# A change to a kernel

A Trainium2 kernel in raw Bass. Each change is traced through the code before it is run; then its result is given, and at the end why.

## The inputs

From the reference program:

~~~python
D_MODEL = 1024
BATCH = 1
SEQ = 512
DEPTH = 2
DN_HEADS = 8
DN_HEAD_DIM = 128
DN_WIDTH = DN_HEADS * DN_HEAD_DIM
DN_CONV = 4
DN_CHUNK = 64
SWA_Q_HEADS = 16
SWA_KV_HEADS = 2
SWA_HEAD_DIM = 64
SWA_GROUP = SWA_Q_HEADS // SWA_KV_HEADS
SWA_WIDTH = SWA_Q_HEADS * SWA_HEAD_DIM
SWA_KV_WIDTH = SWA_KV_HEADS * SWA_HEAD_DIM
WINDOW = 128
SWA_BLOCK = 128
ROPE_THETA = 500000.0
ROPE_DIM = SWA_HEAD_DIM // 4
D_FF = 2816
FFN_CONV = 3
EPS = 1e-6
IN_SIZES = (3 * DN_WIDTH, DN_WIDTH, DN_HEADS, DN_HEADS, SWA_WIDTH, SWA_KV_WIDTH, SWA_KV_WIDTH, D_MODEL, D_MODEL)
IN_TOTAL = 4 * DN_WIDTH + 2 * DN_HEADS + SWA_WIDTH + 2 * SWA_KV_WIDTH + 2 * D_MODEL
DEPTH_2 = 1
CHUNK = 64
LEFT_CHUNKS = 8
BAND_CHUNKS = LEFT_CHUNKS + 1
BAND = BAND_CHUNKS * CHUNK
N_HEADS = 8
HEAD_DIM = 64
ATTN_WIDTH = N_HEADS * HEAD_DIM
MAX_REL = 128
N_REL = CHUNK + MAX_REL
ATTN_SCALE = 1.0 / math.sqrt(HEAD_DIM)
NEG_INF = -1e30
SSM_WIDTH = 512
SSM_GROUP = 16
SSM_GROUPS = SSM_WIDTH // SSM_GROUP
def setup_inputs(seed=0):
    out = dict(first_inputs(seed))
    for name, value in second_inputs(seed + 1).items():
        if name != "x":
            out[name + "_2"] = value
    return out
def setup_inputs(seed=0):
    import zlib
    import numpy as np
    out = dict(_drawn_inputs(seed))
    spreads = {}
    factors = {'norm_mix': 4.42,
     'dn_norm': 6.836,
     'swa_q_norm': 8.0,
     'swa_k_norm': 8.0,
     'swa_sinks': 4.686,
     'norm_ffn': 2.903,
     'ffn_conv_b': 4.975,
     'norm_gain_2': 8.0,
     'rel_bias_2': 8.0,
     'ssm_a_re_2': 64.0,
     'ssm_a_im_2': 64.0,
     'ssm_log_dt_2': 64.0,
     'ssm_b_re_2': 64.0,
     'ssm_b_im_2': 64.0,
     'ssm_c_re_2': 64.0,
     'ssm_c_im_2': 64.0,
     'b_glu_2': 60.488,
     'gate_bias_2': 45.395,
     'final_gain_2': 7.925}
    for name, (base, spread) in spreads.items():
        noise = np.random.default_rng([zlib.crc32(name.encode()), seed]).standard_normal(out[name].shape)
        drawn = base * np.exp(spread * noise) if base else spread * noise
        out[name] = __import__('jax').numpy.asarray(drawn.astype(out[name].dtype))
    for name, factor in factors.items():
        out[name] = (out[name] * factor).astype(out[name].dtype)
    return out
~~~

## The kernel

This version passes the check below. Parts that the changes do not touch are left out, as marked.

~~~python
import math
from contextlib import ExitStack
import numpy as np
import concourse.bass as bass
from concourse import mybir
F32 = mybir.dt.float32
F32R = mybir.dt.float32r
I32 = mybir.dt.int32
ALU = mybir.AluOpType
ACT = mybir.ActivationFunctionType
AX_X = mybir.AxisListType.X
ds = bass.ds
P = 128
D, T, DEPTH = 1024, 512, 2
KD, TT = D // P, T // P
# ... lines 16 to 22 left out
GA_COL = SV_COL + 128
GB_COL = GA_COL + D
HD = 64
# ... lines 26 to 28 left out
MASKED = -1e30
AW = 512
NH2 = 8
N_REL = 192
NG, GC, NS = 32, 16, 64
ST = NG * NS // P
# ... lines 35 to 39 left out
LEVELS = (2, 4, 8, 16, 32, 64)
def constants():
    j, i = np.meshgrid(np.arange(P), np.arange(P), indexing="ij")
    parts = {
        "ident": (j == i),
        "ones": np.ones((P, P)),
        "block_ones": (j // HD == i // HD),
        "upto": (j <= i),
        "before": (j < i),
        "pair": (j % 2 == 0) & (i == j + 1),
    }
    for s in LEVELS:
        col = np.array([c for c in range(P) if (c // s) % 2 == 0])
        parts[f"level{s}"] = ((np.arange(P)[:, None] // s) == (col[None, :] // s + 1))
# ... lines 54 to 60 stand in the diff
    for o in range(P):
        if d[o] < half:
            swap[o + half, o] = -1
        elif d[o] < ROPE_DIM:
            swap[o - half, o] = 1
    parts["swap"] = swap
    inv = np.power(np.float32(ROPE_THETA), -np.arange(half, dtype=np.float32) / np.float32(half))
    parts["inv_freq"] = np.where(d < ROPE_DIM, inv[d % half], 0.0)[:, None]
    parts["half_pi"] = np.full((P, 1), math.pi / 2)
    parts["eps"] = np.full((P, 1), EPS)
    parity = (np.arange(P) // GC) % 2
    parts["parity"] = (parity[:, None] == (np.arange(P) // NS)[None, :])
    b_row = (np.arange(P) // NS)
    parts["b_parity"] = (b_row[:, None] == (np.arange(32) // GC)[None, :])
    parts["flip"] = (j + i == P - 1)
    parts["time"] = np.broadcast_to(np.arange(T), (P, T))
    at, n = {}, 0
    for name, a in parts.items():
        at[name] = (n, a.shape[1])
        n += a.shape[1]
    return np.ascontiguousarray(np.concatenate([a.astype(np.float32) for a in parts.values()], 1)), at
ADA, TM, SW, QKV, ADA_REST, Z, MERGE, WO, UP, DOWN, SLABS = 0, 8, 9, 14, 26, 42, 46, 62, 66, 88, 100
N_ADA, N_REST = TM - ADA, Z - ADA_REST
G_TM, G_SW, G_QKV, G_Z, G_MERGE, G_WO, G_UP, G_DOWN = 0, 2, 12, 36, 44, 76, 84, 128
RING = 2
BANKS = 4
# ... lines 87 to 89 left out
def build(nc, d, out):
    _, where = constants()
    n_const = where[SECOND][0]
    with ExitStack() as ctx:
# ... lines 94 to 96 left out
        def const(name):
            a, n = where[name]
            return cst[:, a:a + n]
        ident, ones = const("ident"), const("ones")
        x = sb("x", [P, KD, T])
        hh, hl = sb("hh", [P, KD, T], F32R), sb("hl", [P, KD, T], F32R)
        ring = sb("ring", [P, RING, 2048])
        kd = sb("kd", [P, 2, P + T])
        vs = sb("vs", [P, TT + 1, P])
        cos_t, sin_t = sb("cos_t", [P, T]), sb("sin_t", [P, T])
        pv = sb("pv", [P, 3 * P])
# ... lines 108 to 111 left out
        sink = sb("sink", [P, 16])
        at_arena = (nc.sbuf_base + 63) // 64 * 64
        split = nc.alloc_sbuf_tensor_at("split", [P, 60, T], F32R, offset=at_arena)
        big = nc.alloc_sbuf_tensor_at("big", [P, 32, T], F32, offset=at_arena)
        sq = nc.alloc_sbuf_tensor_at("sq", [P, KD, T], F32, offset=at_arena + 32 * 4 * T)
        wk = nc.alloc_sbuf_tensor_at("wk", [P, 20, T], F32, offset=at_arena + 40 * 4 * T)
        SPLIT_SQ, SPLIT_WK, SPLIT_W = 32, 40, 52
        ps = [ctx.enter_context(nc.psum_tensor(f"ps{b}", [P, T], F32)) for b in range(8)]
# ... lines 120 to 122 left out
        def over_heads(ap, n=4):
            return ap.unsqueeze(1).broadcast_to([P, n, ap.shape[1]])
# ... lines 125 to 130 left out
        def halves(pt, nk, w=P):
# ... lines 132 to 134 left out
        def products(landed, high_made, low_made, part_made, evacuated):
            def make_high(act, n, e, pt, nk=KD, i=0, step=0, per=0):
                if e == 0:
                    act.wait_ge(landed[n % RING], 16 * (n // RING + 1) + i * (16 * step // RING))
                if not isinstance(i, int) or pt + per * i >= 2:
                    act.wait_ge(part_made, pt - 1 + i * per)
                nc.scalar.activation(halves(pt, nk)[0], slot(n, nk)[:, :, e * P:(e + 1) * P], ACT.Copy).then_inc(high_made, 1)
            def make_low(eng, on, n, e, pt, nk=KD, i=0, per=0):
                eng.wait_ge(high_made, pt + 1 + i * per)
                on.tensor_tensor(halves(pt, nk)[1], slot(n, nk)[:, :, e * P:(e + 1) * P], halves(pt, nk)[0], ALU.subtract
                                 ).then_inc(low_made, 1)
            def run_ahead(make, first, count, pt0, work, nk, rounds, loop, started, ahead):
# ... lines 147 to 156 left out
                            make(ahead, t + 2 - count, pt0 + count * (rounds - 1) + t + 2, KD, 0, 0)
                        work(t, i)
                if not started:
                    one(0, 0)
                    one(1, 0)
                if rounds > 1:
                    with loop(0, rounds - 1) as i:
                        body(i, False)
                body(rounds - 1, True)
            def stage_high(act, first, count, pt0, work, nk=KD, rounds=1, started=False, ahead=None):
                def make(n, e, pt, k, i, per):
                    make_high(act, n, e, pt, k, i, per // 2, per)
                run_ahead(make, first, count, pt0, work, nk, rounds, act.Fori, started, ahead)
            def stage_low(eng, on, first, count, pt0, nk=KD, rounds=1, started=False, ahead=None):
# ... lines 171 to 187 stand in the diff
                return ins
            return make_high, make_low, stage_high, stage_low, gemm, by_token
        def merge_work(g0, part_made, evacuated, stage_high, first, nk, ahead):
            def on_act(act, m_sum, m_high, m_low, merged, bias):
                nc.scalar.sem_inc(m_low, 2)
                def work(t, i):
                    side, m, product = t // 4, t % 2, t // 2 % 2
                    if not product:
                        gt = g0 + t
                        act.wait_ge(part_made, gt + 1 + 8 * i)
                        act.wait_ge(m_low, 2 * i + m + 1)
                        nc.scalar.activation(wk[:, 8 + 2 * side + m, :], ps[gt % BANKS][:, :], ACT.Sigmoid,
                                             bias=bias(side, m, i)).then_inc(evacuated[gt % BANKS], 1)
# ... lines 201 to 205 left out
            def on_dve(dve, m_sum, m_high, m_low, merged):
                with dve.Fori(0, 4) as i:
                    for side in range(2):
                        for m in range(2):
                            gate, gt = g0 + 4 * side + m, g0 + 4 * side + 2 + m
                            a = wk[:, 8 + 2 * side + m, :]
                            dve.wait_ge(evacuated[gate % BANKS], gate // BANKS + 1 + 2 * i)
                            dve.wait_ge(part_made, gt + 1 + 8 * i)
                            nc.vector.tensor_tensor(a, a, ps[gt % BANKS][:, :], ALU.mult).then_inc(evacuated[gt % BANKS], 1)
                            if side:
                                dve.wait_ge(evacuated[gt % BANKS], gt // BANKS + 1 + 2 * i)
                                nc.vector.tensor_tensor(wk[:, 8 + m, :], wk[:, 8 + m, :], wk[:, 10 + m, :], ALU.add
                                                        ).then_inc(m_sum, 1)
                    for m in range(2):
                        dve.wait_ge(m_high, 2 * i + m + 1)
                        nc.vector.tensor_tensor(merged[1][:, ds(2 * i + m, 1), :], wk[:, 8 + m, :].unsqueeze(1),
                                                merged[0][:, ds(2 * i + m, 1), :], ALU.subtract).then_inc(m_low, 1)
            return on_act, on_dve
        def norm(sem, name, gains, shifts, whole=None):
            squared, summed, rs, scaled, high = (sem(name + s) for s in ("_squared", "_summed", "_rs", "_scaled", "_high"))
            dst = wk[:, 4:12, :] if whole is None else whole
            with nc.Block() as block:
                @block.tensor
                def _(pe):
                    for k in range(KD):
                        pe.wait_ge(squared, k + 1)
                        nc.tensor.matmul(ps[7][:, :], ones, wk[:, k % 2, :], start=(k == 0), stop=(k == KD - 1)
                                         ).then_inc(summed, 1)
                @block.scalar
                def _(act):
# ... lines 236 to 241 left out
                    nc.scalar.activation(wk[:, 2, :], ps[7][:, :], ACT.Ln, bias=eps, scale=1 / D).then_inc(rs, 1)
                    act.wait_ge(rs, 1)
                    nc.scalar.activation(wk[:, 3, :], wk[:, 2, :], ACT.Exp, scale=-0.5).then_inc(rs, 1)
                    if whole is None:
                        for k in range(KD):
                            act.wait_ge(scaled, k + 1)
                            nc.scalar.activation(hh[:, k, :], dst[:, k, :], ACT.Identity,
                                                 bias=0.0 if shifts is None else shifts[:, k:k + 1]).then_inc(high, 1)
                @block.vector
                def _(dve):
                    dve.wait_ge(rs, 2)
                    def low(k):
                        dve.wait_ge(high, k + 1)
# ... lines 255 to 267 left out
            def sem(name):
                s = st.enter_context(nc.semaphore(name))
                setup_sems.append(s.num)
                return s
# ... lines 272 to 281 left out
                def _(sp):
                    sp.dma_start(cst[:, 0:n_const], d["consts"][:, 0:n_const]).then_inc(cst_in, 16)
                    sp.dma_start(crow, d["c"].rearrange("a (k p) -> (a k) p", p=P)).then_inc(c_in, 16)
                    sp.dma_start(posi, d["positions"][0, :].partition_broadcast(P)).then_inc(pos_in, 16)
                    sp.dma_start(xt, d["x"][0].rearrange("(t p) c -> p t c", p=P)).then_inc(x_in, 16)
                @block.gpsimd
                def _(pool):
                    nc.gpsimd.memset(kd[:, :, 0:P], 0.0).then_inc(pads, 1)
                    nc.gpsimd.memset(vs[:, 0, :], 0.0).then_inc(pads, 1)
# ... lines 291 to 337 left out
        with ExitStack() as st:
            layer_sems = []
            def sem(name):
                s = st.enter_context(nc.semaphore(name))
                layer_sems.append(s.num)
                return s
# ... lines 344 to 346 left out
            high_made, low_made = sem("high_made"), sem("low_made")
            part_made = sem("part_made")
            evacuated = [sem(f"evacuated{b}") for b in range(BANKS)]
            make_high, make_low, stage_high, stage_low, gemm, by_token = products(
# ... lines 351 to 374 left out
            def load_slab(sp, l, n, i=0, step=0):
# ... lines 376 to 384 left out
                if n < TM or ADA_REST <= n < Z:
                    c0 = 256 * (n if n < TM else n - ADA_REST + N_ADA)
# ... lines 387 to 400 left out
                elif n < WO:
                    w, c0 = ((d["w_in"], GA_COL), (d["w_dn_out"], 0), (d["w_in"], GB_COL), (d["w_swa_out"], 0)
# ... lines 403 to 413 left out
            with nc.Fori(0, DEPTH) as l:
# ... lines 415 to 423 left out
                with nc.Block() as block:
                    @block.sync
                    def _(sp):
                        for n in range(RING):
                            load_slab(sp, l, n)
                        at = 0
# ... lines 430 to 474 left out
                    def _(act):
                        act.wait_ge(sink_in, 16)
                        act.wait_ge(gate_in, 32)
# ... lines 478 to 489 left out
                with nc.Block() as block:
                    @block.sync
                    def _(sp):
                        for n in range(TM + RING, QKV + RING):
                            load_slab(sp, l, n)
# ... lines 495 to 527 left out
                    def _(act):
# ... lines 529 to 545 left out
                        nc.scalar.activation(beta, ab[:, :, 8:16], ACT.Exp, scale=-1.0).then_inc(ab_act, 1)
                        act.wait_ge(ab_dve, 3)
                        nc.scalar.activation(tb, tb, ACT.Exp, scale=-1.0).then_inc(ab_act, 1)
                        act.wait_ge(ab_act, 3)
                        nc.scalar.activation(tb, tb, ACT.Ln, bias=1.0).then_inc(ab_act, 1)
# ... lines 551 to 559 left out
                        for j in range(NSW):
# ... lines 561 to 566 left out
                            act.wait_ge(part_made, G_SW + j + 1)
# ... lines 568 to 573 left out
                    def _(dve):
                        dve.wait_ge(tm_kept, 2)
                        nc.vector.tensor_tensor(ta, ab[:, :, 0:8], small[:, 8:16].unsqueeze(1).broadcast_to([P, TT, 8]),
                                                ALU.add).then_inc(ab_dve, 1)
# ... lines 578 to 582 left out
                        nc.vector.tensor_scalar(beta, beta, 1.0, None, ALU.add).then_inc(ab_dve, 1)
# ... lines 584 to 592 left out
                        def rope(j):
# ... lines 594 to 600 left out
                            nc.vector.tensor_tensor(dst, wk[:, 6 + j % 2, :], wk[:, 8, :], ALU.add).then_inc(w_rot, 1)
                        for j in range(NSW):
# ... lines 603 to 611 left out
                            nc.vector.sem_inc(evacuated[(G_SW + j) % BANKS], 1)
                            if j >= 1:
                                rope(j - 1)
                        rope(NSW - 1)
                    @block.gpsimd
                    def _(pool):
                        make_low(pool, nc.gpsimd, TM, 0, G_TM)
                        pool.wait_ge(high_made, G_TM + 2)
                        nc.gpsimd.tensor_tensor(ab_split[1], ab_raw, ab_split[0], ALU.subtract).then_inc(low_made, 1)
                        for j in range(2):
                            make_low(pool, nc.gpsimd, SW, j, G_SW + j)
                        for j in range(NSW):
                            if j + 2 < NSW:
                                make_low(pool, nc.gpsimd, SW + j // 2 + 1, j % 2, G_SW + j + 2)
                            pool.wait_ge(w_scaled, j + 1)
                            if j >= 2:
# ... lines 628 to 812 stand in the diff
                        @block.tensor
                        def _(pe):
                            nc.tensor.sem_inc(summed, 2)
                            with pe.Fori(0, tiles // 2) as i:
                                for e in range(2):
                                    pe.wait_ge(squared, 2 * i + e + 1)
                                    pe.wait_ge(scaled, 2 * i + e + 1)
                                    nc.tensor.matmul(ps[4 + e][:, :], ones, wk[:, e, :], start=True, stop=True
                                                     ).then_inc(summed, 1)
                        @block.scalar
                        def _(act):
                            exp_ln_tables()
                            nc.scalar.sem_inc(scaled, 2)
# ... lines 826 to 857 left out
                (d_p, d_pc, d_tp, d_t, d_tt, d_ttc, d_ks, d_r, d_vn, d_vnc, d_o, d_ds, d_state, d_ostored) = (
                    sem("d_" + s) for s in ("p", "pc", "tp", "t", "tt", "ttc", "ks", "r", "vn", "vnc", "o", "ds",
# ... lines 860 to 876 left out
                with nc.Block() as block:
# ... lines 878 to 885 left out
                    def _(pool):
                        with pool.Fori(0, TT) as i:
                            pool.wait_ge(d_state, 2 * i + 2)
                            pool.wait_ge(d_ostored, 2 * i + 2)
                            nc.gpsimd.tensor_copy(vc, big[:, 16:24, ds(i * P, P)]).then_inc(d_vcopied, 1)
                            for g in range(2):
                                at = 6 * i + 3 * g
                                pool.wait_ge(d_vprod, 8 * i + 4 * g + 4)
                                nc.gpsimd.tensor_tensor(L[g], L[g], over_heads(const("before")), ALU.mult).then_inc(d_pool, 1)
# ... lines 895 to 1095 left out
                with nc.Block() as block:
                    @block.sync
                    def _(sp):
                        for n in range(Z + RING, MERGE + RING):
                            load_slab(sp, l, n)
                    @block.gpsimd
                    def _(pool):
                        stage_low(pool, nc.gpsimd, Z, 8, G_Z, ahead=MERGE)
                    @block.tensor
                    def _(pe):
                        for t in range(8):
                            gemm(pe, G_Z + t, (hh, hl))
                    @block.scalar
                    def _(act):
                        def high(t):
                            act.wait_ge(z_mult, t + 1)
                            nc.scalar.activation(o_dn[0][:, t, :], wk[:, t, :], ACT.Copy).then_inc(z_high, 1)
# ... lines 1113 to 1148 left out
                    def _(pool):
                        stage_low(pool, nc.gpsimd, MERGE, 8, G_MERGE, rounds=4, started=True, ahead=WO)
# ... lines 1151 to 1157 left out
                    def _(act):
                        merge_act(act, m_sum, m_high, m_low, merged, lambda side, m, i: 0.0)
                    @block.vector
                    def _(dve):
                        merge_dve(dve, m_sum, m_high, m_low, merged)
                with nc.Block() as block:
                    @block.sync
                    def _(sp):
                        for n in range(WO + RING, UP + RING):
                            load_slab(sp, l, n)
                    @block.scalar
                    def _(act):
                        stage_high(act, WO, 8, G_WO, lambda t, i: None, started=True, ahead=UP)
                    @block.gpsimd
                    def _(pool):
                        stage_low(pool, nc.gpsimd, WO, 8, G_WO, started=True, ahead=UP)
                    @block.tensor
                    def _(pe):
                        for t in range(8):
                            gemm(pe, G_WO + t, merged)
# ... lines 1178 to 1190 left out
                with nc.Block() as block:
# ... lines 1192 to 1201 left out
                    def _(pool):
                        stage_low(pool, nc.gpsimd, UP, 8, G_UP, rounds=5, started=True, ahead=UP + 20)
                        stage_low(pool, nc.gpsimd, UP + 20, 4, G_UP + 40, started=True, ahead=DOWN)
# ... lines 1205 to 1212 left out
                    def _(dve):
                        nc.vector.sem_inc(u_mult, 4)
                        def conv(j, i=0):
                            gt = up_a(j)
                            y, bank = wk[:, 4 + j % 4, :], ps[gt % BANKS]
# ... lines 1218 to 1273 left out
                    def _(act):
                        stage_high(act, DOWN, 12, G_DOWN, lambda t, i: None, nk=DOWN_K, rounds=2, started=True)
                    @block.gpsimd
                    def _(pool):
                        stage_low(pool, nc.gpsimd, DOWN, 12, G_DOWN, nk=DOWN_K, rounds=2, started=True)
# ... lines 1279 to 1311 left out
            def sem(name):
                return st.enter_context(nc.semaphore("b_" + name))
# ... lines 1314 to 1432 left out
                    def step(ins):
                        steps[0] += 1
                        ins.then_inc(s_step, 1)
                        dve.wait_ge(s_step, steps[0])
# ... lines 1437 to 1497 left out
                def _(sp):
                    for n in range(RING, RING + 2):
                        load_slab_2(sp, n)
                @block.tensor
                def _(pe):
                    for t in range(4):
                        gemm(pe, T_U + t, (hh, hl))
                @block.gpsimd
                def _(pool):
                    stage_low(pool, nc.gpsimd, U2, 4, T_U)
                @block.scalar
                def _(act):
                    def keep(t, i):
                        act.wait_ge(part_made, T_U + t + 1)
                        nc.scalar.activation(u2[:, t, :], ps[t][:, :], ACT.Copy).then_inc(evacuated[t], 1)
                    stage_high(act, U2, 4, T_U, keep)
# ... lines 1514 to 1529 left out
                def _(sp):
                    for n in range(2 * RING, GLU2 + RING):
                        load_slab_2(sp, n)
# ... lines 1533 to 1768 left out
                def _(sp):
                    for n in range(GLU2 + RING, MERGE2 + RING):
                        load_slab_2(sp, n)
                @block.tensor
                def _(pe):
                    pe.wait_ge(g_gelu, 8)
                    for t in range(8):
                        gemm(pe, T_GLU + t, y_split, nk=4)
                @block.gpsimd
                def _(pool):
                    stage_low(pool, nc.gpsimd, GLU2, 8, T_GLU, nk=4, ahead=MERGE2)
# ... lines 1780 to 1831 left out
                def _(sp):
                    for n in range(MERGE2 + RING, WO2 + RING):
                        load_slab_2(sp, n)
                @block.tensor
                def _(pe):
                    with pe.Fori(0, 4) as i:
                        for n, rhs in enumerate(((hh, hl), attn, (hh, hl), ssm)):
                            for e in range(2):
                                gemm(pe, T_MERGE + 2 * n + e, rhs, nk=merge_k[n], i=i, per=8)
                @block.gpsimd
                def _(pool):
                    stage_low(pool, nc.gpsimd, MERGE2, 8, T_MERGE, nk=merge_k, rounds=4, started=True, ahead=WO2)
                @block.scalar
                def _(act):
                    merge_act(act, m_sum, m_high, m_low, merged,
                              lambda side, m, i: pv[:, ds(20 + 8 * side + m + 2 * i, 1)])
                @block.vector
                def _(dve):
                    merge_dve(dve, m_sum, m_high, m_low, merged)
            with nc.Block() as block:
                @block.sync
                def _(sp):
                    for n in range(WO2 + RING, SLABS2):
                        load_slab_2(sp, n)
                @block.tensor
                def _(pe):
                    for t in range(8):
                        gemm(pe, T_WO + t, merged)
                @block.scalar
                def _(act):
                    stage_high(act, WO2, 8, T_WO, lambda t, i: None, started=True)
                @block.gpsimd
                def _(pool):
                    stage_low(pool, nc.gpsimd, WO2, 8, T_WO, started=True)
# ... lines 1866 to 1874 left out
            def sem(name):
                return st.enter_context(nc.semaphore(name))
# ... lines 1877 to 1891 left out
                def _(act):
                    for n in range(2 * TT):
                        act.wait_ge(o_turned, n + 1)
                        nc.scalar.activation(rowsT[:, n // 2, (n % 2) * T:(n % 2 + 1) * T], ps[n % 4][:, :], ACT.Copy
                                             ).then_inc(o_copied, 1)
# ... lines 1897 to 1908 left out
    table, _ = constants()
# ... lines 1910 to 1918 left out
~~~

## The check

Each version is built for the chip and then run in the instruction-level simulator with its race detector on. The run must end, and the outputs must be finite and agree with the reference within bounds. A version can fail by a data race, a semaphore race, a deadlock, NaN or inf, wrong values, a read of memory that it has not written, or a refusal by the build. The simulator fills memory that was never written with NaN and refuses most reads of bytes that still belong to an earlier tile.

## Change 1, to the kernel above

~~~diff
--- before.py
+++ after.py
@@ -54,7 +54,6 @@
     q, k = np.meshgrid(np.arange(P), np.arange(2 * P), indexing="ij")
     rel = q + P - k
     parts["window"] = np.where((rel >= 0) & (rel < P), 0.0, MASKED)
-    parts["ahead"] = np.concatenate([np.full((P, P), MASKED)] + (TT - 1) * [parts["window"][:, :P]], 1)
     d = np.arange(P) % HD
     half = ROPE_DIM // 2
     swap = np.zeros((P, P))
@@ -171,17 +170,19 @@
                 def make(n, e, pt, k, i, per):
                     make_low(eng, on, n, e, pt, k, i, per)
                 run_ahead(make, first, count, pt0, lambda t, i: None, nk, rounds, eng.Fori, started, ahead)
-            def gemm(pe, gt, rhs, nk=KD, i=0, per=0, weights=None, m=P):
-                pe.wait_ge(low_made, gt + 1 + i * per)
-                if gt >= BANKS:
-                    pe.wait_ge(evacuated[gt % BANKS], gt // BANKS + i * (per // BANKS))
+            def gemm(pe, gt, rhs, nk=KD, i=0, per=0, weights=None, m=P, half=None):
+                if half != 1:
+                    pe.wait_ge(low_made, gt + 1 + i * per)
+                    if gt >= BANKS:
+                        pe.wait_ge(evacuated[gt % BANKS], gt // BANKS + i * (per // BANKS))
                 w_high, w_low = weights or halves(gt, nk)
-                for k in range(nk):
+                for k in range(nk) if half is None else range(half * nk // 2, (half + 1) * nk // 2):
                     for w, r in ((w_high, rhs[0]), (w_high, rhs[1]), (w_low, rhs[0])):
                         ins = nc.tensor.matmul(ps[gt % BANKS][0:m, :], w[:, k, :], r[:, k, :],
                                                start=(k == 0 and w is w_high and r is rhs[0]),
                                                stop=(k == nk - 1 and w is w_low))
-                ins.then_inc(part_made, 1)
+                if half != 0:
+                    ins.then_inc(part_made, 1)
             def by_token(bank, whole, n=P):
                 for t in range(TT):
                     ins = nc.tensor.transpose(bank[:, n * t:n * t + n], whole[:, t * P:(t + 1) * P], ident[0:n, 0:n])
@@ -628,185 +629,177 @@
                                 pool.wait_ge(w_rot, 2 * (j - 1))
                             nc.gpsimd.tensor_tensor(wk[:, 6 + j % 2, :], wk[:, 4 + j % 2, :], cos_t[:, :], ALU.mult
                                                     ).then_inc(w_cos, 1)
-                a_mid, a_mask = sem("a_mid"), sem("a_mask")
-                a_copied, a_scored, a_pre, a_exp, a_post, a_tp, a_tc, a_out, a_done = (
-                    sem("a_copied"), sem("a_scored"), sem("a_pre"), sem("a_exp"), sem("a_post"), sem("a_tp"),
+                a_mid = sem("a_mid")
+                a_scored, a_pre, a_exp, a_post, a_tp, a_tc, a_out, a_done = (
+                    sem("a_scored"), sem("a_pre"), sem("a_exp"), sem("a_post"), sem("a_tp"),
                     sem("a_tc"), sem("a_out"), sem("a_done"))
-                qb = big[:, 0:2, :].rearrange("p a (m t) -> p (a m) t", t=P)
-                vb = big[:, 2, 0:2 * P].rearrange("p (b c) -> p b c", b=2)
-                kb = big[:, 8, :].rearrange("p (g t) -> p g t", g=2)
-                window = big[:, 2, 2 * P:4 * P]
-                NU = 8
+                c_tap = sem("c_tap")
+                NU, LAG, QKV_TILES, SILU = 8, 3, 24, 4
+                units = NU * TT
+                def width(u):
+                    return P if u < NU else 2 * P
                 def s1(u):
-                    return big[:, 4 + u % 4, :]
+                    return big[:, 24 + u % 4, :]
+                def turned(u):
+                    return big[:, 28 + u % 2, :]
                 def st_(u, n, w=2):
-                    return big[:, 3, 16 * (u % 4) + 2 * n:16 * (u % 4) + 2 * n + w]
+                    return big[:, 30, 16 * (u % 4) + 2 * n:16 * (u % 4) + 2 * n + w]
+                def two(ap, u):
+                    return ap[:, 0:2 * width(u)].rearrange("p (j k) -> p j k", j=2)
+                def slots(t):
+                    first = 3 * (t // 2) + (2 if t % 2 else 0)
+                    return (first,) if t % 2 else (first, first + 1)
                 with nc.Block() as block:
                     @block.sync
                     def _(sp):
-                        pass
-                    @block.gpsimd
-                    def _(pool):
-                        nc.gpsimd.sem_inc(a_done, 4)
-                        with pool.Fori(0, TT) as i:
-                            pool.wait_ge(a_done, 4 * i + 4)
-                            nc.gpsimd.tensor_copy(vb, vs[:, ds(i, 2), :]).then_inc(a_copied, 1)
-                    @block.tensor
-                    def _(pe):
-                        with pe.Fori(0, TT) as i:
-                            pe.wait_ge(a_copied, 3 * i + 3)
-                            def scores(u):
-                                w, par = u // 2, u % 2
-                                if u >= 4:
-                                    pe.wait_ge(a_pre, 5 * (u - 4) + 1 + 5 * NU * i)
-                                for j in range(2):
-                                    m = 2 * w + j
-                                    ins = nc.tensor.matmul(ps[u % 4][:, 256 * j:256 * j + 256],
-                                                           qb[HD * par:HD * par + HD, m, :],
-                                                           kb[HD * par:HD * par + HD, m // 4, :],
-                                                           start=True, stop=True)
-                                ins.then_inc(a_scored, 1)
-                            def turn(u):
-                                pe.wait_ge(a_post, u + 1 + NU * i)
-                                if u >= 2:
-                                    pe.wait_ge(a_tc, u - 1 + NU * i)
-                                for n in range(4):
-                                    ins = nc.tensor.transpose(ps[4 + u % 2][:, n * P:(n + 1) * P],
-                                                              s1(u)[:, n * P:(n + 1) * P], ident)
-                                ins.then_inc(a_tp, 1)
-                            def values(u):
-                                w, par = u // 2, u % 2
-                                pe.wait_ge(a_tc, u + 1 + NU * i)
-                                if u % 2 == 0 and u >= 4:
-                                    pe.wait_ge(a_done, w - 1 + 4 + 4 * i)
-                                for j in range(2):
-                                    g = (2 * w + j) // 4
-                                    for b in range(2):
-                                        ins = nc.tensor.matmul(ps[6 + w % 2][HD * par:HD * par + HD, j * P:(j + 1) * P],
-                                                               vb[:, b, HD * g:HD * g + HD],
-                                                               wk[:, u % 2, (2 * j + b) * P:(2 * j + b + 1) * P],
-                                                               start=(b == 0), stop=(b == 1))
-                                ins.then_inc(a_out, 1)
-                            for u in range(NU + 3):
-                                if u < NU:
-                                    scores(u)
-                                if 2 <= u < NU + 2:
-                                    turn(u - 2)
-                                if u >= 3:
-                                    values(u - 3)
-                    @block.vector
-                    def _(dve):
-                        nc.vector.tensor_copy(window[:, P:2 * P], const("window")[:, P:2 * P])
-                        with dve.Fori(0, TT) as i:
-                            dve.wait_ge(a_done, 4 * i + 4)
-                            nc.vector.tensor_copy(qb, sq[:, :, ds(i * P, P)]).then_inc(a_copied, 1)
-                            nc.vector.tensor_copy(kb, kd[:, :, ds(i * P, 2 * P)]).then_inc(a_copied, 1)
-                            nc.vector.tensor_copy(window[:, 0:P], const("ahead")[:, ds(i * P, P)]).then_inc(a_mask, 1)
-                            dve.wait_ge(a_mask, i + 1)
-                            def before(u):
-                                w, par = u // 2, u % 2
-                                dve.wait_ge(a_scored, u + 1 + NU * i)
-                                if u >= 4:
-                                    dve.wait_ge(a_tp, u - 3 + NU * i)
-                                at = 5 * u + 5 * NU * i
-                                nc.vector.scalar_tensor_tensor(
-                                    out=s1(u).rearrange("p (j k) -> p j k", j=2),
-                                    in0=ps[u % 4][:, :].rearrange("p (j k) -> p j k", j=2), scalar=HD ** -0.5,
-                                    in1=over_heads(window, 2), op0=ALU.mult, op1=ALU.add).then_inc(a_pre, 1)
-                                dve.wait_ge(a_pre, at + 1)
-                                nc.vector.tensor_reduce(st_(u, 0), s1(u).rearrange("p (j k) -> p j k", j=2), AX_X, ALU.max
-                                                        ).then_inc(a_pre, 1)
-                                dve.wait_ge(a_pre, at + 2)
-                                hs = sink[:, 4 * w + par:4 * w + par + 3:2]
-                                nc.vector.tensor_tensor(st_(u, 0), st_(u, 0), hs, ALU.max).then_inc(a_pre, 1)
-                                dve.wait_ge(a_pre, at + 3)
-                                nc.vector.tensor_tensor(st_(u, 1), hs, st_(u, 0), ALU.subtract).then_inc(a_pre, 1)
-                                nc.vector.tensor_scalar(st_(u, 2), st_(u, 0), -1.0, None, ALU.mult).then_inc(a_pre, 1)
-                            def after(u):
-                                dve.wait_ge(a_exp, 3 * u + 3 + 3 * NU * i)
-                                nc.vector.tensor_tensor(st_(u, 4), st_(u, 3), st_(u, 1), ALU.add).then_inc(a_mid, 1)
-                                dve.wait_ge(a_mid, 2 * u + 1 + 2 * NU * i)
-                                nc.vector.reciprocal(st_(u, 5), st_(u, 4)).then_inc(a_mid, 1)
-                                dve.wait_ge(a_mid, 2 * u + 2 + 2 * NU * i)
-                                for j in range(2):
-                                    ins = nc.vector.tensor_scalar(s1(u)[:, 256 * j:256 * j + 256], s1(u)[:, 256 * j:256 * j + 256],
-                                                                  st_(u, 5)[:, j:j + 1], None, ALU.mult)
-                                ins.then_inc(a_post, 1)
-                            for u in range(NU + 1):
-                                if u < NU:
-                                    before(u)
-                                if u >= 1:
-                                    after(u - 1)
-                    @block.scalar
-                    def _(act):
-                        with act.Fori(0, TT) as i:
-                            def exps(u):
-                                act.wait_ge(a_pre, 5 * u + 5 + 5 * NU * i)
-                                for j in range(2):
-                                    nc.scalar.activation(s1(u)[:, 256 * j:256 * j + 256], s1(u)[:, 256 * j:256 * j + 256], ACT.Exp,
-                                                         bias=st_(u, 2)[:, j:j + 1], accum_out=st_(u, 3)[:, j:j + 1]
-                                                         ).then_inc(a_exp, 1)
-                                nc.scalar.activation(st_(u, 1), st_(u, 1), ACT.Exp).then_inc(a_exp, 1)
-                            def copies(u):
-                                act.wait_ge(a_tp, u + 1 + NU * i)
-                                if u >= 2:
-                                    act.wait_ge(a_out, u - 1 + NU * i)
-                                nc.scalar.activation(wk[:, u % 2, :], ps[4 + u % 2][:, :], ACT.Copy).then_inc(a_tc, 1)
-                            def store(w):
-                                act.wait_ge(a_out, 2 * w + 2 + NU * i)
-                                nc.scalar.activation(sq[:, 2 * w:2 * w + 2, ds(i * P, P)],
-                                                     ps[6 + w % 2][:, 0:2 * P].rearrange("p (m t) -> p m t", m=2), ACT.Copy
-                                                     ).then_inc(a_done, 1)
-                            for u in range(NU + 3):
-                                if u < NU:
-                                    exps(u)
-                                if 2 <= u < NU + 2:
-                                    copies(u - 2)
-                                if u >= 3 and (u - 3) % 2 == 1:
-                                    store((u - 3) // 2)
-                c_tap, c_silu = sem("c_tap"), sem("c_silu")
-                with nc.Block() as block:
-                    @block.sync
-                    def _(sp):
-                        for n in range(QKV + RING, QKV + 4):
-                            load_slab(sp, l, n)
-                        with sp.Fori(1, 3) as i:
-                            for n in range(QKV, QKV + 4):
-                                load_slab(sp, l, n, i, 4)
-                        for n in range(ADA_REST, ADA_REST + RING):
+                        for n in range(QKV + RING, ADA_REST + RING):
                             load_slab(sp, l, n)
                     @block.gpsimd
                     def _(pool):
-                        stage_low(pool, nc.gpsimd, QKV, 8, G_QKV, rounds=3)
+                        for t in range(QKV_TILES):
+                            make_low(pool, nc.gpsimd, QKV + t // 2, t % 2, G_QKV + t)
                     @block.tensor
                     def _(pe):
-                        with pe.Fori(0, 3) as i:
-                            for t in range(8):
-                                gemm(pe, G_QKV + t, (hh, hl), i=i, per=8)
+                        def scores(u):
+                            i, w, par = u // NU, u % NU // 2, u % 2
+                            if u >= 2:
+                                pe.wait_ge(a_pre, 5 * (u - 2) + 1)
+                            for j in range(2):
+                                m = 2 * w + j
+                                ins = nc.tensor.matmul(ps[4 + u % 2][:, width(u) * j:width(u) * (j + 1)],
+                                                       sq[HD * par:HD * par + HD, m, i * P:(i + 1) * P],
+                                                       kd[HD * par:HD * par + HD, m // 4, (i + 2) * P - width(u):(i + 2) * P],
+                                                       start=True, stop=True)
+                            ins.then_inc(a_scored, 1)
+                        def turn(u):
+                            pe.wait_ge(a_post, u + 1)
+                            if u >= 1:
+                                pe.wait_ge(a_tc, u)
+                            for n in range(2 * width(u) // P):
+                                ins = nc.tensor.transpose(ps[6][:, n * P:(n + 1) * P], s1(u)[:, n * P:(n + 1) * P], ident)
+                            ins.then_inc(a_tp, 1)
+                        def values(u):
+                            i, w, par, nb = u // NU, u % NU // 2, u % 2, width(u) // P
+                            pe.wait_ge(a_tc, u + 1)
+                            if u % 2 == 0 and u >= 4:
+                                pe.wait_ge(a_done, u // 2 - 1)
+                            for j in range(2):
+                                g, c0 = (2 * w + j) // 4, 256 * (w % 2) + P * j
+                                for b in range(nb):
+                                    ins = nc.tensor.matmul(ps[7][HD * par:HD * par + HD, c0:c0 + P],
+                                                           vs[:, i + 2 - nb + b, HD * g:HD * g + HD],
+                                                           turned(u)[:, (nb * j + b) * P:(nb * j + b + 1) * P],
+                                                           start=(b == 0), stop=(b == nb - 1))
+                            ins.then_inc(a_out, 1)
+                        def step(u):
+                            if u < units:
+                                scores(u)
+                            if LAG <= u < units + LAG:
+                                turn(u - LAG)
+                            if LAG < u <= units + LAG:
+                                values(u - LAG - 1)
+                        for t in range(QKV_TILES):
+                            gemm(pe, G_QKV + t, (hh, hl), half=0)
+                            step(slots(t)[0])
+                            gemm(pe, G_QKV + t, (hh, hl), half=1)
+                            if t % 2 == 0:
+                                step(slots(t)[1])
                     @block.vector
                     def _(dve):
-                        with dve.Fori(0, 3) as i:
-                            for t in range(8):
-                                gt = G_QKV + t
-                                y, bank = wk[:, t % 4, :], ps[gt % BANKS]
-                                dve.wait_ge(part_made, gt + 1 + 8 * i)
-                                dve.wait_ge(c_silu, t + 1 + 8 * i)
-                                w = [pv[:, ds(P + 24 * tap + t + 8 * i, 1)] for tap in range(4)]
-                                nc.vector.tensor_scalar(y, bank[:, :], w[3], None, ALU.mult).then_inc(c_tap, 1)
-                                for s in (1, 2, 3):
-                                    dve.wait_ge(c_tap, 3 * t + s + 24 * i)
-                                    nc.vector.scalar_tensor_tensor(out=y[:, s:], in0=bank[:, 0:T - s], scalar=w[3 - s],
-                                                                   in1=y[:, s:], op0=ALU.mult, op1=ALU.add
-                                                                   ).then_inc(c_tap if s < 3 else evacuated[gt % BANKS], 1)
+                        def before(u):
+                            w, par = u % NU // 2, u % 2
+                            dve.wait_ge(a_scored, u + 1)
+                            if u >= 4:
+                                dve.wait_ge(a_tp, u - 3)
+                            mask = const("window")[:, 2 * P - width(u):2 * P]
+                            nc.vector.scalar_tensor_tensor(
+                                out=two(s1(u), u), in0=two(ps[4 + u % 2], u), scalar=HD ** -0.5,
+                                in1=over_heads(mask, 2), op0=ALU.mult, op1=ALU.add).then_inc(a_pre, 1)
+                            dve.wait_ge(a_pre, 5 * u + 1)
+                            nc.vector.tensor_reduce(st_(u, 0), two(s1(u), u), AX_X, ALU.max).then_inc(a_pre, 1)
+                            dve.wait_ge(a_pre, 5 * u + 2)
+                            hs = sink[:, 4 * w + par:4 * w + par + 3:2]
+                            nc.vector.tensor_tensor(st_(u, 0), st_(u, 0), hs, ALU.max).then_inc(a_pre, 1)
+                            dve.wait_ge(a_pre, 5 * u + 3)
+                            nc.vector.tensor_tensor(st_(u, 1), hs, st_(u, 0), ALU.subtract).then_inc(a_pre, 1)
+                            nc.vector.tensor_scalar(st_(u, 2), st_(u, 0), -1.0, None, ALU.mult).then_inc(a_pre, 1)
+                        def after(u):
+                            dve.wait_ge(a_exp, 3 * u + 3)
+                            nc.vector.tensor_tensor(st_(u, 4), st_(u, 3), st_(u, 1), ALU.add).then_inc(a_mid, 1)
+                            dve.wait_ge(a_mid, 2 * u + 1)
+                            nc.vector.reciprocal(st_(u, 5), st_(u, 4)).then_inc(a_mid, 1)
+                            dve.wait_ge(a_mid, 2 * u + 2)
+                            for j in range(2):
+                                half = s1(u)[:, width(u) * j:width(u) * (j + 1)]
+                                ins = nc.vector.tensor_scalar(half, half, st_(u, 5)[:, j:j + 1], None, ALU.mult)
+                            ins.then_inc(a_post, 1)
+                        def step(u):
+                            if u < units:
+                                before(u)
+                            if 2 <= u < units + 2:
+                                after(u - 2)
+                        def conv(t):
+                            gt = G_QKV + t
+                            y, bank = big[:, t, :], ps[gt % BANKS]
+                            dve.wait_ge(part_made, gt + 1)
+                            w = [pv[:, P + 24 * tap + t:P + 24 * tap + t + 1] for tap in range(4)]
+                            nc.vector.tensor_scalar(y, bank[:, :], w[3], None, ALU.mult).then_inc(c_tap, 1)
+                            for s in (1, 2, 3):
+                                dve.wait_ge(c_tap, 3 * t + s)
+                                nc.vector.scalar_tensor_tensor(out=y[:, s:], in0=bank[:, 0:T - s], scalar=w[3 - s],
+                                                               in1=y[:, s:], op0=ALU.mult, op1=ALU.add
+                                                               ).then_inc(c_tap if s < 3 else evacuated[gt % BANKS], 1)
+                        for t in range(QKV_TILES):
+                            step(slots(t)[0])
+                            conv(t)
+                            if t % 2 == 0:
+                                step(slots(t)[1])
                     @block.scalar
                     def _(act):
-                        nc.scalar.sem_inc(c_silu, 4)
-                        def silu(t, i):
+                        def exps(u):
+                            act.wait_ge(a_pre, 5 * u + 5)
+                            for j in range(2):
+                                half = s1(u)[:, width(u) * j:width(u) * (j + 1)]
+                                nc.scalar.activation(half, half, ACT.Exp, bias=st_(u, 2)[:, j:j + 1],
+                                                     accum_out=st_(u, 3)[:, j:j + 1]).then_inc(a_exp, 1)
+                            nc.scalar.activation(st_(u, 1), st_(u, 1), ACT.Exp).then_inc(a_exp, 1)
+                        def copies(u):
+                            act.wait_ge(a_tp, u + 1)
+                            if u >= 2:
+                                act.wait_ge(a_out, u - 1)
+                            nc.scalar.activation(turned(u)[:, 0:2 * width(u)], ps[6][:, 0:2 * width(u)], ACT.Copy).then_inc(a_tc, 1)
+                        def store(w):
+                            i, m, c0 = w // 4, 2 * (w % 4), 256 * (w % 2)
+                            act.wait_ge(a_out, 2 * w + 2)
+                            nc.scalar.activation(sq[:, m:m + 2, i * P:(i + 1) * P],
+                                                 ps[7][:, c0:c0 + 2 * P].rearrange("p (m t) -> p m t", m=2), ACT.Copy
+                                                 ).then_inc(a_done, 1)
+                        def step(u):
+                            if u < units:
+                                exps(u)
+                            if LAG <= u < units + LAG:
+                                copies(u - LAG)
+                            if LAG < u <= units + LAG and (u - LAG - 1) % 2 == 1:
+                                store((u - LAG - 1) // 2)
+                        def silu(t):
                             gt = G_QKV + t
-                            act.wait_ge(evacuated[gt % BANKS], gt // BANKS + 1 + 2 * i)
-                            nc.scalar.activation(big[:, ds(t + 8 * i, 1), :], wk[:, t % 4, :].unsqueeze(1), ACT.Silu
-                                                 ).then_inc(c_silu, 1)
-                        stage_high(act, QKV, 8, G_QKV, silu, rounds=3)
+                            act.wait_ge(evacuated[gt % BANKS], gt // BANKS + 1)
+                            nc.scalar.activation(big[:, t, :], big[:, t, :], ACT.Silu)
+                        def high(t):
+                            make_high(act, QKV + t // 2, t % 2, G_QKV + t)
+                        high(0)
+                        high(1)
+                        for t in range(QKV_TILES):
+                            step(slots(t)[0])
+                            if t + 2 < QKV_TILES:
+                                high(t + 2)
+                            if t % 2 == 0:
+                                step(slots(t)[1])
+                            if t % SILU == SILU - 1 and t + 1 < QKV_TILES:
+                                for n in range(max(t - SILU, 0), t):
+                                    silu(n)
+                        for t in range(QKV_TILES - SILU - 1, QKV_TILES):
+                            silu(t)
                 def normalise(name, tiles, scale, weight):
                     squared, summed, rs, scaled = (sem(name + s) for s in ("_squared", "_summed", "_rs", "_scaled"))
                     with nc.Block() as block:
~~~

### Trace

1. The hunks, in order.
 - `constants` drops "ahead".
 - `gemm` gains `half`: k 0..3 or 4..7, waits skipped for half 1, `part_made` skipped for half 0.
 - The attention block and the QKV convolution block become one. Attention leaves wk and big 0..8 for big 24..30. Its banks become 4, 5 (scores), 6 (turn) and 7 (values).
 - Convolution output goes straight into `big[:, t, :]`, with an in-place Silu. Semaphores `a_mask`, `a_copied` and `c_silu` go.
 - All loops are unrolled, and slabs 16..27 are loaded directly.

2. Constants. Does the narrower mask keep the meaning? The first eight units use `const("window")[:, P:2P]`, where rel = q + P - k is q minus the local key. Later units use all 256 columns. "ahead" masked the whole previous block for query block 0, and the new code omits those keys. Masked scores contributed nothing, so the softmax is the same. `n_const` follows the table by name.

3. Split gemm. For tile 0, gt=12: half 0 waits `low_made` 13 and `evacuated[0]` 3, then issues k=0..3 with start only at k=0. Half 1 issues k=4..7 with stop at k=7 and increments `part_made` to 13. Between them only banks 4..7 are written. The `first_mm` clearing covers one bank by quadrants (the Trainium skill, PSUM page), so the open sum in bank 0 keeps its bits. Half 1 comes after half 0 in PE's program order, so half 1 inherits half 0's waits. Other callers leave half=None and get the old path.

4. Slot count. t=0 gives (0,1), t=1 gives (2), t=2 gives (3,4), t=22 gives (33,34), t=23 gives (35). Scores run for u=0..31, turns at slots 3..34, values at 4..35, so values(31) is reached. DVE's after(31) is at slot 33. Stores run at 5, 7, ..., 35, which is 16 stores.

5. Weights. `high(t)` waits `part_made >= gt - 1`: high(2), pt=14, waits 13, hence gemm 0 has finished reading that halves buffer. `make_low` waits `high_made` pt+1, and gemm waits `low_made`. Slab n has landed count 16*(n//2+1), the absolute count the old looped form reached (n=14 with i=1, step 4: 128+32=160, equal to n=18). Inside `load_slab` the printed lines do not show the slot waits or column formula for n=18..25; the numbering 14+12=26=ADA_REST is consistent.

6. Could the interleaving deadlock? ACT issues high(0) and high(1). PE does gemm(0) half 0 and scores(0), DVE before(0), ACT exps(0). high(2) needs gemm(0) half 1, which PE issues right after step 0. DVE conv(0) needs the same. At slot 3, turn(0) needs `a_post` 1 from after(0) at DVE slot 2, which needs `a_exp` 3 from slot 0; copies(0) then meets `a_tp` 1. At slot 5, turn(2) needs `a_tc` 2 from ACT slot 4; values(1) needs the same; copies(2) needs `a_out` 1; store(0) needs `a_out` 2. At slot 8, values(4) needs `a_done` 1 from ACT slot 5. At slot 35 values(31) needs `a_tc` 32 from slot 34. gemm(t) needs high(t), issued in ACT tile t-2, and conv(t-4). Every dependence points to an earlier slot, or within one from PE to DVE to ACT; no cycle.

7. Silu coverage: t=3 does 0..2, t=7 does 3..6, t=11 7..10, t=15 11..14, t=19 15..18, and the end does 19..23. Each once. Each waits `evacuated[gt % 4] >= gt // 4 + 1`, incremented by tap s=3, the last writer of `y`. For t=0 that is 4, after three earlier uses per bank. `c_tap` gains three per tile, matching 3t+s, so each tap waits for its predecessor.

8. Score banks and s1. scores(u) waits `a_pre >= 5(u-2)+1`, the DVE read of bank 4+u%2. before(u) overwrites s1(u%4) after `a_tp >= u-3`, the completed turn(u-4). The first eight units use columns 0:256 and read only those. Statistics st_(u) end at column 60 in row 30; `a_tp` implies `a_post` of u-4, so the old readers have finished.

9. Same-engine reads on DVE: each max, sink max and subtraction waits 5u+1, 5u+2 or 5u+3. The last two instructions both read st 0 and write different fields. after waits `a_mid` 2u+1 and 2u+2. ACT exps wait 5u+5, then write halves and accumulators separately. These are closed by explicit waits, as the Vector page requires.

10. Indices. The kd slice for i=0 is 128:256, for i=3 it is 384:640, and 640 is P+T. vs index for i=0 is 1, for i=3 3 and 4, the last being TT. m//4 selects the KV group. Store w=15 gives m=6, i=3, the queries of units 30 and 31, whose scores are complete through `a_out`. vs and kd have earlier writers.

11. SBUF. Conv outputs fill big 0..23; s1 24..27, turned 28..29, statistics 30. sq is outside big. turned(u) is overwritten after `a_out >= u-1`, completed values(u-2). Whether an older live value sits in big 24..30 is in left-out declarations; no printed line places one there.

12. Bank 6. turn(u) waits `a_tc >= u`, so copies(u-1) has finished reading; copies waits `a_tp`. Fully ordered by bank.

13. Bank 7. values for even u waits `a_done >= u//2 - 1`. values(4) waits store(0), the last reader of columns 0:256. But does values(2), writing columns 256:512, wait for store(0)? It waits `a_tc` 3, and ACT slot 5 issues copies(2) before store(0). turn(3) before it needs `a_post` 4 and `a_tc` 3, and the half gemm needs a high made two tiles earlier. None of these follows store(0). No byte is shared, yet a store read and a values write can touch one bank and quadrant; the PSUM page calls that a collision when the accesses coincide.

14. How near are they? Once copies(2) completes, ACT can start the 256-column store if `a_out` 2 is met, while PE must still run the four transposes of turn(3) before values(2). If PE is ahead of that count, the store follows values(1), with a half gemm, scores(6) and turn(3) between. So an overlap needs an unusual delay on ACT. The same spacing holds at w=7 and w=14.

15. Weighing. No certain deadlock, byte race, index error or count error appears. The riskiest new access is the ACT read of bank 7 in store(w) beside values(2w+2). Its bytes are closed by `pe.wait_ge(a_done, u // 2 - 1)` and its distance in time by turn(2w+3), though no semaphore orders the bank. The forecast is a pass, with a bank conflict as the main alternative.

Verdict before the run: it passes the check (chance of passing: 62 in 100).

### Result

The version failed with a data race.

~~~text
PsumBankConflict: PSUM bank conflict (core 0): PE WRITE(ps7) and the earlier Activation READ(ps7) both use PSUM bank 7, partitions 0-31, and nothing orders them: the earlier instruction is Activation instruction #107 and engine PE is only synchronized with Activation instructions through #106.
Prior Instruction I-3345 : ACT Activation wait:S[a_out]>=2 out=[dt.float32@sq_51_set:[[4096, 128], [512, 2], [1, 128]]] in=[dt.float32@ps7_set:[[512, 128], [1, 256]], 0, 1, 0] func=ActivationFunctionType.Copy  update:S[a_done]++1
Current Instruction I-1672 :  PE Matmult wait:S[a_tc]>=3 out=[dt.float32@ps7_set+256:[[512, 64], [1, 128]]] in=[dt.float32@big_50_set+14336:[[16384, 128], [1, 128]], dt.float32@vs_set+128:[[640, 128], [1, 64]]] start_tensor_calc=True stop_tensor_calc=True tile_size=(128, 64) tile_position=(0, 0) 
~~~

## Trying a fix

Step 13 found this fault: ACT instruction #107, I-3345, is `store(0)` reading ps7; I-1672 is the write of `values(2)` at ps7+256, waiting only `a_tc` 3. Each even unit from 2 must wait for the previous store, so `a_done` must reach `u // 2`.

~~~diff
--- before.py
+++ after.py
@@ -682,6 +682,6 @@
                             i, w, par, nb = u // NU, u % NU // 2, u % 2, width(u) // P
                             pe.wait_ge(a_tc, u + 1)
-                            if u % 2 == 0 and u >= 4:
-                                pe.wait_ge(a_done, u // 2 - 1)
+                            if u % 2 == 0 and u >= 2:
+                                pe.wait_ge(a_done, u // 2)
                             for j in range(2):
                                 g, c0 = (2 * w + j) // 4, 256 * (w % 2) + P * j
~~~

`values(2w+2)` now waits for `a_done` w+1, and odd units follow in PE order, so bank 7 is closed. `store(w)` sits at ACT slot 2w+5 and the waiting write at PE slot 2w+6, so no cycle appears; the last wait is 15 of 16 stores. Banks 4, 5 and 6 already wait for their readers. The main remaining risk is in the left-out slot waits of `load_slab` or a later fault that this early stop hid. Chance of passing: 84 in 100.

The patched version passed the check.

The run confirms that the wait on `a_done` orders bank 7 and that no second fault hid behind it in this check; the patched version was not run on a chip. The patch cures the fault and keeps the merged block. It gives up the overlap of `store(w)` with `values(2w+2)`. Another place would be ACT's `step`: with `store` issued before `copies`, the existing wait on `a_tc` would cover the store. That order was not run.

## Why change 1 failed

The deciding rule is in the Trainium skill's PSUM page: two engines must be ordered per bank and quadrant, even on disjoint columns. Before the change, `ps[6 + w % 2]` put neighbouring pairs in different banks, so waiting for the store before last was enough. On a chip, a real overlap raises `PSUM_COLLISION` and mostly spoils the read. Whether this schedule overlaps there was not run.

The trace in hindsight. Step 13 found the exact pair and recorded that nothing `values(2)` waits for follows `store(0)`. Steps 14 and 15 then discounted it, calling for "an unusual delay on ACT" and treating the "distance in time" as closed by `turn(2w+3)`. Distance in time is not an order, and the check fails on accesses that nothing orders.

Step 14 also miscounted. `turn(3)` has width 128, so it issues two transposes, not four. Two half gemms, not one, lie between `values(1)` and `values(2)`. The spacing at w=7 and w=14 is not the same: `turn(17)` and `turn(31)` issue four transposes each, and one half gemm lies between.

Step 15 was right that the wait `u // 2 - 1` closes the bytes and that no semaphore orders the bank. Its false step was to forecast a pass all the same: the wait protects reuse of the same columns, while the bank is shared by both halves.

To carry over. When a change packs two alternating PSUM banks into halves of one, recompute every reader/writer wait for the whole bank. Each write must be ordered against another engine's reads of either half in the same quadrants. Instructions in between do not give that order unless one of them waits for it.
